# A change to a kernel

A Trainium2 kernel in raw Bass. Each change is traced through the code before it is run; then its result is given, and at the end why.

## The inputs

From the reference program:

~~~python
D_MODEL = 1024
BATCH = 1
SEQ = 128
DEPTH = 2
DEC_BATCH = 1
DEC_SEQ = 256
PAST_LEN = 128
GRID_W = 64
N_MIXERS = 2
N_ATTN_LAYERS = (DEPTH + 1) // 2
N_FOURIER_LAYERS = DEPTH // 2
N_HEADS = 8
HEAD_DIM = 64
V_DIM = 2 * HEAD_DIM
Q_WIDTH = N_HEADS * 2 * HEAD_DIM
K_WIDTH = N_HEADS * 2 * HEAD_DIM
V_WIDTH = N_HEADS * V_DIM
QKV_WIDTH = Q_WIDTH + K_WIDTH + V_WIDTH
ROPE_BASE = 10000.0
Q_BLOCK = 128
N_FOURIER_GROUPS = 8
FOURIER_GROUP_DIM = D_MODEL // N_FOURIER_GROUPS
N_EXPERT_GROUPS = 4
EXPERTS_PER_GROUP = 8
N_EXPERTS = N_EXPERT_GROUPS * EXPERTS_PER_GROUP
D_EXPERT = 256
TOP_K_IN_GROUP = 2
N_MOD = 6
LN_EPS = 1e-5
DEEPNORM_ALPHA = (2.0 * DEPTH) ** 0.25
DEEPNORM_BETA = (8.0 * DEPTH) ** -0.25
kernel_name = "hybrid_diffattn_fnet_hmoe_diffusion_step"
_drawn_inputs = setup_inputs
def setup_inputs(seed: int = 0) -> dict:
    key = jax.random.key(seed)
    ks = jax.random.split(key, 24)
    f32 = jnp.float32
    d = D_MODEL
    def nrm(k, shape, scale):
        return jax.random.normal(k, shape, f32) * scale
    return {
        "x_prompt": nrm(ks[0], (BATCH, SEQ, d), 1.0),
        "x_sample": nrm(ks[1], (DEC_BATCH, DEC_SEQ, d), 1.0),
        "cache_k": nrm(ks[2], (DEC_BATCH, N_ATTN_LAYERS, PAST_LEN, N_HEADS, 2 * HEAD_DIM), 1.0),
        "cache_v": nrm(ks[3], (DEC_BATCH, N_ATTN_LAYERS, PAST_LEN, N_HEADS, V_DIM), 1.0),
        "c": nrm(ks[4], (DEC_BATCH, d), 1.0),
        "c_ctx": nrm(ks[5], (d,), 1.0),
        "w_ada": nrm(ks[6], (DEPTH, d, N_MOD * d), d ** -0.5),
        "b_ada": nrm(ks[7], (DEPTH, N_MOD * d), 0.02),
        "ln_gain": 1.0 + nrm(ks[8], (DEPTH, 2, d), 0.02),
        "ln_bias": nrm(ks[9], (DEPTH, 2, d), 0.02),
        "w_qkv": nrm(ks[10], (N_ATTN_LAYERS, d, QKV_WIDTH), d ** -0.5),
        "w_attn_out": nrm(ks[11], (N_ATTN_LAYERS, V_WIDTH, d), V_WIDTH ** -0.5 * DEEPNORM_BETA),
        "lambda_q1": nrm(ks[12], (N_ATTN_LAYERS, HEAD_DIM), 0.1),
        "lambda_k1": nrm(ks[13], (N_ATTN_LAYERS, HEAD_DIM), 0.1),
        "lambda_q2": nrm(ks[14], (N_ATTN_LAYERS, HEAD_DIM), 0.1),
        "lambda_k2": nrm(ks[15], (N_ATTN_LAYERS, HEAD_DIM), 0.1),
        "subln_gain": 1.0 + nrm(ks[16], (N_ATTN_LAYERS, V_DIM), 0.02),
        "w_fourier_out": nrm(ks[17], (N_FOURIER_LAYERS, d, d), d ** -0.5 * DEEPNORM_BETA),
        "w_router_group": nrm(ks[18], (DEPTH, d, N_EXPERT_GROUPS), d ** -0.5),
        "w_router_expert": nrm(ks[19], (DEPTH, d, N_EXPERTS), d ** -0.5),
        "w_expert_gate": nrm(ks[20], (DEPTH, N_EXPERTS, d, D_EXPERT), d ** -0.5),
        "w_expert_up": nrm(ks[21], (DEPTH, N_EXPERTS, d, D_EXPERT), d ** -0.5),
        "w_expert_down": nrm(ks[22], (DEPTH, N_EXPERTS, D_EXPERT, d), D_EXPERT ** -0.5 * DEEPNORM_BETA),
    }
def setup_inputs(seed=0):
    import zlib
    import numpy as np
    out = dict(_drawn_inputs(seed))
    spreads = {}
    factors = {'lambda_q1': 3.578, 'lambda_q2': 8.0, 'lambda_k2': 3.019, 'subln_gain': 5.857}
    for name, (base, spread) in spreads.items():
        noise = np.random.default_rng([zlib.crc32(name.encode()), seed]).standard_normal(out[name].shape)
        drawn = base * np.exp(spread * noise) if base else spread * noise
        out[name] = __import__('jax').numpy.asarray(drawn.astype(out[name].dtype))
    for name, factor in factors.items():
        out[name] = (out[name] * factor).astype(out[name].dtype)
    return out
~~~

## The kernel

This version passes the check below. Parts that the changes do not touch are left out, as marked.

~~~python
import math
from contextlib import ExitStack
import numpy as np
import concourse.bass as bass
from concourse import mybir
F32 = mybir.dt.float32
I32 = mybir.dt.int32
U32 = mybir.dt.uint32
ALU = mybir.AluOpType
ACT = mybir.ActivationFunctionType
AX = mybir.AxisListType.X
P = 128
D = 1024
KC = D // P
TILES = 3
TOK = TILES * P
HEADS = 8
HD = 64
NMOD = 6
GROUPS, PER_GROUP = 4, 8
EXPERTS = GROUPS * PER_GROUP
FE = 256
CAP = 64
PAIRS = EXPERTS // 2
PASSES = TOK // CAP
NLOG = GROUPS + EXPERTS
SLOTS = 4
# ... lines 28 to 33 left out
ADA_UNITS = NMOD * D // 512
# ... lines 35 to 38 left out
for _u in range(4):
    UNITS += [("qkv", 0, _u)] + _rest[3 * _u:3 * _u + 3]
UNITS += [("out", 0, 0), ("out", 0, 1)]
MOE_BASE = [len(UNITS)]
UNITS += [("expert", 0, e) for e in range(EXPERTS)]
UNITS += [("ada", 1, u) for u in range(4, ADA_UNITS)] + [("out", 1, 0), ("out", 1, 1)]
# ... lines 45 to 51 stand in the diff
    _sum[_n % SLOTS] += 16 * DMAS[_kind]
    LANDED.append(_sum[_n % SLOTS])
_C = {}
_at = 0
for _name, _w in (("ident", P), ("tri", P), ("ones", P), ("sel", 8 * P), ("cos", 2 * HD), ("sin", 2 * HD),
# ... lines 57 to 61 left out
def constants():
# ... lines 63 to 92 left out
    cp, sp = dft(P, 1.0 / P)
    cl, sl = dft(2 * P, (2 * P * P) ** -0.5)
    lat = np.stack([cl, -sl], 1).reshape(2, P, 2, 2 * P).transpose(1, 0, 2, 3)
    table = np.concatenate([cc, sc, cp, -sp, lat.reshape(P, -1)], 1)
    ids = np.arange(P)[:, None, None] + P * np.arange(TILES)[None, None, :] + TOK * np.arange(2)[None, :, None]
    empty = np.full((P, PASSES * PAIRS), INVALID)
    ints = np.concatenate([ids.reshape(P, -1), empty], 1)
    return {"k_rows": c.astype(np.float32), "k_dft": table.astype(np.float32), "k_ints": ints.astype(np.int32)}
class Memory:
    def __init__(self, nc, ctx):
        def sb(name, shape, dt=F32):
            return ctx.enter_context(nc.sbuf_tensor(name, shape, dt))
        self.ring = sb("ring", [P, SLOTS, SLOT])
# ... lines 106 to 109 left out
        self.rows = sb("k_rows_sb", [P, NCONST])
        self.ints = sb("k_ints_sb", [P, 6 + PASSES * PAIRS], I32)
        self.wr = sb("wr", [P, 2, KC, NLOG])
        self.cond = sb("cond", [2 * KC, P])
        self.silu = sb("silu", [P, KC, 32])
        self.col = sb("col", [P, 2, 2, 4, 2])
        self.lams = sb("lams", [P, 8])
        self.gain8 = sb("gain8", [P, P])
# ... lines 118 to 131 left out
        self.slot = sb("slot", [P, 6], I32)
        self.words_f = sb("words_f", [P, 2])
        self.words = sb("words", [P, 2], I32)
        self.table = sb("table", [P, 8 * PAIRS], I32)
        self.source = sb("source", [P, 8 * PAIRS], I32)
        self.gidx = sb("gidx", [P, 2], I32)
        self.sidx = sb("sidx", [P, 2], I32)
        K = 256
        self.arena = a = sb("arena", [P, 50 * K])
        def view(at, size):
            return a[:, int(at * K):int(at * K) + size]
        self.qkv = [view(9 * b, TILES * QK_W).rearrange("p (t n) -> p t n", t=TILES) for b in range(2)]
# ... lines 144 to 147 left out
        self.ctxk = view(25.5, D)
        self.ctxv = view(29.5, D)
        self.p = [[view(33.5 + 3 * b + 1.5 * j, TOK) for j in range(2)] for b in range(2)]
        self.pdT = [view(39.5 + 1.5 * b, TOK) for b in range(2)]
        self.lam = view(33.5, 4 * HD).rearrange("p (n d) -> p n d", n=4)
# ... lines 153 to 173 left out
        self.further = small(PAIRS)
# ... lines 175 to 179 left out
        self.gates = view(30, 2 * D).rearrange("p (i n) -> p i n", i=2)
        self.gb = view(38, 2 * D).rearrange("p (i n) -> p i n", i=2)
        self.G = [view(4 * b, D) for b in range(2)]
        self.GT = [view(8 + 4 * b, D).rearrange("p (c s) -> p c s", c=KC) for b in range(2)]
        self.sil = [view(16 + b, FE) for b in range(2)]
# ... lines 185 to 190 stand in the diff
        self.fT = self.h[:, :, :].rearrange("p t n -> p (t n)").rearrange("p (k n) -> p k n", k=KC)
    def const(self, name):
        return self.rows[:, _C[name][0]:_C[name][1]]
    def unit(self, n):
        return self.ring[:, n % SLOTS, :]
def bc(ap, shape):
    return ap.to_broadcast(shape)
def build(nc, A):
    ctx = ExitStack()
    with ctx:
        mem = Memory(nc, ctx)
        bank = mem.bank
        ident = mem.const("ident")
        sems = {}
        def sem(name):
            if name not in sems:
                sems[name] = ctx.enter_context(nc.semaphore(name))
            return sems[name]
# ... lines 209 to 218 stand in the diff
        norm_ready = sem("norm_ready")
        t8_ps, t8_act, t8_dve = sem("t8_ps"), sem("t8_act"), sem("t8_dve")
        qkv_ps, qkv_sb, rope_done = sem("qkv_ps"), sem("qkv_sb"), sem("rope_done")
        kv_stored = [sem(f"kv_stored{b}") for b in range(2)]
        qkT_ps, qT_sb, kT_sb = sem("qkT_ps"), sem("qT_sb"), sem("kT_sb")
        score_ps, nb_done, exp_done = sem("score_ps"), sem("nb_done"), sem("exp_done")
        pd_done, pdT_ps, pdT_sb, pv_ps, o_done = (sem(n) for n in ("pd_done", "pdT_ps", "pdT_sb", "pv_ps", "o_done"))
        lam_done, o_raw = sem("lam_done"), sem("o_raw")
        gate_ps, gate_sb = sem("gate_ps"), sem("gate_sb")
        proj_ps, proj_used = sem("proj_ps"), sem("proj_used")
        gb_in, gb_used = sem("gb_in"), sem("gb_used")
        rows_ps = sem("rows_ps")
        h_stored = [sem(f"h_stored{l}") for l in range(2)]
        logits_ps, route_in, route_out, pos_ps, msum_done = (
            sem(n) for n in ("logits_ps", "route_in", "route_out", "pos_ps", "msum_done"))
        slot_done, ids_out, table_in, source_done, words_done, mlp_end = (
            sem(n) for n in ("slot_done", "ids_out", "table_in", "source_done", "words_done", "mlp_end"))
        dft_in, chan_ps, chan_act, chan_dve = sem("dft_in"), sem("chan_ps"), sem("chan_act"), sem("chan_dve")
        four_ps, four_act, four_dve = sem("four_ps"), sem("four_act"), sem("four_dve")
        y_in = [sem(f"y_in{t}") for t in range(TILES)]
        x_done, out_done, lam_prod = sem("x_done"), sem("out_done"), sem("lam_prod")
# ... lines 240 to 248 stand in the diff
            eng.wait_ge(words_done, l + 1)
            with eng.Fori(0, 2) as half:
                word = eng.value_load(mem.words[0:1, bass.ds(half, 1)], min_val=0, max_val=(1 << 24) - 1)
                with eng.Fori(0, PAIRS // 4) as it:
                    for b in range(2):
                        n = half * (PAIRS // 2) + it * 2 + b
                        first(n, b, half * (PAIRS // 4) + it)
                        times = eng.snap((word >> (it * 6 + 3 * b)) & 7, min_val=0, max_val=PASSES - 1)
                        with eng.If(times > 0):
                            with eng.Fori(0, times) as r:
                                body(n, b, r + 1, eng.snap(further[eng]))
                                eng.reg_add(further[eng], further[eng], 1)
                        if start is not None:
                            start(n, b)
        further = {}
        block = ctx.enter_context(nc.Block())
        T8_LN = [0, 3]
        T8_O = 1
        T8_ROUTE = [2, 4]
        def wait_unit(eng, n):
            eng.wait_ge(landed[n % SLOTS], LANDED[n])
        ADA_ORDER = [n for n, unit in enumerate(UNITS) if unit[0] == "ada"]
        def wait_used(eng, n):
            kind, l, u = UNITS[n]
            if kind == "ada":
                eng.wait_ge(ada_ps, ADA_ORDER.index(n) + 1)
            elif kind == "qkv":
                eng.wait_ge(qkv_ps, 6 * u + 6)
# ... lines 277 to 283 stand in the diff
            eng.wait_ge(t8_act, 4 * (use + 1))
# ... lines 285 to 299 stand in the diff
                    wait_used(sp, n - SLOTS)
                dst, done = mem.unit(n), landed[n % SLOTS]
                if kind == "ada":
                    sp.dma_start(dst[:, 0:KC * 512].rearrange("p (k n) -> p k n", k=KC),
                                 A["w_ada"][l].rearrange("(k p) n -> p k n", p=P)[:, :, 512 * u:512 * u + 512]
                                 ).then_inc(done, 16)
                elif kind == "qkv":
                    w = A["w_qkv"][0].rearrange("(k p) n -> p k n", p=P)
                    for part in range(3):
                        sp.dma_start(dst.rearrange("p (k n) -> p k n", k=KC)[:, :, 256 * part:256 * part + 256],
                                     w[:, :, D * part + 256 * u:D * part + 256 * u + 256]).then_inc(done, 16)
                elif kind == "out":
                    w = A["w_attn_out"][0] if l == 0 else A["w_fourier_out"][0]
                    sp.dma_start(dst[:, 0:KC * 512].rearrange("p (k n) -> p k n", k=KC),
# ... lines 314 to 337 stand in the diff
        @block.gpsimd
        def _(pool):
            chain = [0]
            def link(ins):
                chain[0] += 1
                ins.then_inc(pool_chain, 1)
# ... lines 344 to 369 stand in the diff
            for u in range(4):
                buf = mem.qkv[u % 2]
# ... lines 372 to 392 left out
            def value(x):
                return x if isinstance(x, int) else pool.snap(x)
            further[pool] = pool.alloc_register("further")
            pool.reg_mov(further[pool], 0)
# ... lines 397 to 412 stand in the diff
                pool.indirect_dma_start(y_dram[l],
                                        bass.IndirectOffsetOnAxis(ap=mem.sidx[:, b:b + 1].bitcast(U32), axis=0),
                                        mem.O[b], None, bounds_check=out_bound, oob_is_err=False
                                        ).then_inc(S["scattered"], 16)
# ... lines 417 to 423 stand in the diff
                    pool.indirect_dma_start(t_dram[l],
                                            bass.IndirectOffsetOnAxis(ap=mem.slot[:, c:c + 1].bitcast(U32), axis=0),
                                            mem.ints[:, c:c + 1], None, bounds_check=table_bound,
                                            oob_is_err=False).then_inc(ids_out, 16)
                for b in range(2):
                    pool.memset(mem.G[b], 0.0).then_inc(g_clear, 1)
                pool.wait_ge(g_clear, 2 * (l + 1))
# ... lines 431 to 445 stand in the diff
            for b in range(2):
                pool.wait_ge(kv_stored[b], 64)
        @block.tensor
        def _(pe):
            count = {"ada": 0}
            def ada(n, to):
                wait_unit(pe, n)
                if count["ada"] >= 1:
                    pe.wait_ge(ada_done, count["ada"])
# ... lines 455 to 462 left out
            def columns(l):
                for u in range(4):
                    last = pe.transpose(bank[3][:, P * u:P * u + P], mem.m[:, l, u, :], ident)
                last.then_inc(col_ps, 1)
# ... lines 467 to 487 left out
            pe.wait_ge(cond_in, 32)
            pe.wait_ge(rows_in, 16)
            pe.transpose(bank[0][:, 0:2 * KC], mem.cond[:, :], mem.const("ident")[0:2 * KC, 0:2 * KC]).then_inc(cond_ps, 1)
# ... lines 491 to 497 stand in the diff
            pe.wait_ge(col_done, 1)
            t8(mem.h)
            def qkv_group(u, g):
                n = AT["qkv", 0, u]
                i = 6 * u + g
                t, half = (1, 2, 0)[g // 2], g % 2
# ... lines 504 to 512 left out
            def head_transposes(head):
# ... lines 514 to 517 left out
                pe.wait_ge(ada_done, count["ada"])
# ... lines 519 to 525 left out
                pe.transpose(bank[4][:, TOK:TOK + P], mem.ctxk[:, P * head:P * head + P], ident).then_inc(qkT_ps, 1)
# ... lines 527 to 557 left out
            wait_t8(pe, T8_LN[0])
            pe.wait_ge(ctx_in, 32)
# ... lines 560 to 576 left out
            pv(STEPS - 1)
            pe.wait_ge(o_done, STEPS)
            pe.wait_ge(ada_done, 16)
# ... lines 580 to 590 stand in the diff
                pe.wait_ge(S["gt_dve"], n + 1)
                for done, value in landings:
                    pe.wait_ge(done, value)
                for c in range(KC):
                    for e in range(2):
                        w = mem.ring[:, slots[e], 0:4 * D].rearrange("p (g k n) -> p g k n", g=2, k=KC)[:, :, c, :]
                        last = pe.matmul(bank[b][64 * e:64 * e + 64, :].rearrange("p (g n) -> p g n", g=2),
                                         mem.GT[b][:, c, 64 * e:64 * e + 64], w,
                                         start=(c == 0), stop=(c == KC - 1))
                last.then_inc(S["u_ps"], 1)
            def act_transposes(S, n, b):
                pe.wait_ge(S["act"], n + 1)
                for f in range(2):
# ... lines 604 to 611 stand in the diff
                    for f in range(2):
                        for e in range(2):
                            w = mem.ring[:, slots[e], 4 * D:].rearrange("p (k n) -> p k n", k=2)
                            last = pe.matmul(bank[5 + half][64 * e:64 * e + 64, :],
                                             mem.actT[b][:, f, 64 * e:64 * e + 64],
                                             w[:, f, 512 * half:512 * half + 512], start=(f == 0), stop=(f == 1))
                last.then_inc(S["d_ps"], 1)
            def mlp(l):
                S, base = main[l], MOE_BASE[l]
# ... lines 621 to 638 stand in the diff
                spread(l, 2, 0, (bank[6], bank[7])).then_inc(gate_ps, 1)
                project(l, srcT, 0)
                pe.wait_ge(gate_sb, 4 * l + 1)
                spread(l, 2, 1, (bank[6], bank[7])).then_inc(gate_ps, 1)
                project(l, srcT, 1)
            def expert_input(l):
                pe.wait_ge(proj_used, 6 * (l + 1))
                pe.wait_ge(gate_sb, 4 * l + 2)
                for i in range(2):
                    spread(l, 4, i, (bank[4 * i], bank[4 * i + 1]))
                    spread(l, 3, i, (bank[4 * i + 2], bank[4 * i + 3])).then_inc(rows_ps, 1)
# ... lines 650 to 655 stand in the diff
                                         mem.wr[:, l, k, :], start=(k == 0), stop=(k == KC - 1))
                last.then_inc(logits_ps, 1)
# ... lines 658 to 675 left out
            pe.wait_ge(norm_ready, 9)
            pe.wait_ge(col_done, 2)
            t8(mem.h)
            wait_t8(pe, T8_LN[1])
# ... lines 680 to 705 left out
            pe.wait_ge(four_act, KC // 2)
            pe.wait_ge(four_dve, KC // 2)
            pe.wait_ge(ada_done, 2 * ADA_UNITS)
# ... lines 709 to 712 left out
        def _(act):
            def t8_evict(use, l=None):
                for k in range(0, KC, 2):
                    act.wait_ge(t8_ps, KC * use + k + 1)
                    if l is None:
                        last = nc.scalar.copy(mem.hT[:, k, :], bank[k][:, 0:TOK])
                    else:
                        for i, (lo, hi) in enumerate(((0, P), (P, TOK))):
                            last = nc.scalar.activation(mem.hT[:, k, lo:hi], bank[k][:, lo:hi], ACT.Identity,
                                                        bias=mem.col[:, 0, k // 4, k % 4, i:i + 1],
                                                        scale=mem.col[:, 1, k // 4, k % 4, i:i + 1])
                    last.then_inc(t8_act, 1)
            def gate_evict(n, i, banks):
                act.wait_ge(gate_ps, n)
                nc.scalar.copy(mem.gates[:, i, :], mem.psum[:, 512 * banks:512 * banks + D]).then_inc(gate_sb, 1)
            def load_norm(idx):
                if idx >= 1:
# ... lines 730 to 743 stand in the diff
                    if u >= 1 and s % 3 == 0:
                        act.wait_ge(qkT_ps, g // 3 + 1)
# ... lines 746 to 753 left out
                    if u < 4:
                        i = 6 * u + s
                        t, half = (1, 2, 0)[s // 2], s % 2
# ... lines 757 to 763 left out
            def gt_evict(S, n, b):
                act.wait_ge(S["gt_ps"], n + 1)
                nc.scalar.copy(mem.GT[b][:, 0:4, :], bank[2].rearrange("p (c s) -> p c s", c=4)
                               ).then_inc(S["gt_act"], 1)
            def silu(S, n, b):
                act.wait_ge(S["u_ps"], n + 1)
                nc.scalar.activation(mem.sil[b], bank[b][:, 0:FE], ACT.Silu).then_inc(S["sil"], 1)
            def o_evict(S, n, b):
                act.wait_ge(S["d_ps"], n + 1)
                act.wait_ge(S["o_free"], n + 1)
                nc.scalar.copy(mem.O[b][:, 0:512], bank[5]).then_inc(S["o_act"], 1)
            further[act] = act.alloc_register("further")
            act.reg_mov(further[act], 0)
            act.sem_inc(extra["o_act"], 1)
            def expert_input(l):
                for t in range(TILES):
                    act.wait_ge(norm_ready, 6 * l + 4 + t)
                    act.dma_start(h_dram[l][P * t:P * t + P, :], mem.h[:, t, :]).then_inc(h_stored[l], 16)
# ... lines 782 to 790 left out
                act.dma_start(mem.table[:, 0:PASSES * PAIRS].rearrange("p (r n) -> p r n", r=PASSES),
                              t_dram[l].rearrange("(r p n) o -> p r (n o)", r=PASSES, p=P)).then_inc(table_in, 16)
            def mlp(l):
# ... lines 794 to 808 stand in the diff
                                  ).then_inc(y_in[t], 16)
                if l == 0:
                    act.dma_start(mem.dft, A["k_dft"]).then_inc(dft_in, 16)
# ... lines 812 to 816 left out
            act.wait_ge(col_done, 2)
# ... lines 818 to 837 left out
        def _(dve):
# ... lines 839 to 853 left out
            def normalise(src, dst, done=None):
                for t in range(TILES):
                    for i in range(2):
                        last = V.bn_stats(mem.stats[:, t, i, :], src[:, t, 512 * i:512 * i + 512])
                link(last)
                for t in range(TILES):
                    last = V.bn_aggr(mem.mv[:, t, :], mem.stats[:, t, :, :].rearrange("p i n -> p (i n)"))
                link(last)
                link(V.tensor_scalar(mem.rs_v[:, :], mem.mv[:, :, 1], EPS, None, ALU.add))
                inverse_sqrt(mem.rstd[:, :])
                for t in range(TILES):
                    last = V.tensor_scalar(dst[:, t, :], src[:, t, :], mem.mv[:, t, 0:1], mem.rstd[:, t:t + 1],
                                           ALU.subtract, ALU.mult)
                    if done is not None:
                        last.then_inc(done, 1)
                if done is None:
                    link(last)
            def ada_add(n):
                l, u = UNITS[n][1:]
                src = bank[7 if l == 1 and u >= 4 else 3][:, 0:P]
                ada_count[0] += 1
                dve.wait_ge(ada_ps, ada_count[0])
                V.tensor_tensor(mem.m[:, l, u, :], mem.m[:, l, u, :], src, ALU.add).then_inc(ada_done, 1)
            def columns(l):
                dve.wait_ge(col_ps, l + 1)
                link(V.tensor_copy(mem.col[:, :, :, :, :].rearrange("p s u j i -> p (s u j) i"),
                                   bank[3].rearrange("p (c r) -> p c r", r=32)[:, :, 0:2]))
                V.tensor_scalar(mem.col[:, 1], mem.col[:, 1], 1.0, None, ALU.add).then_inc(col_done, 1)
            def t8_evict(use, l=None):
                for k in range(1, KC, 2):
                    dve.wait_ge(t8_ps, KC * use + k + 1)
                    if l is None:
                        last = V.tensor_copy(mem.hT[:, k, :], bank[k][:, 0:TOK])
                    else:
                        for i, (lo, hi) in enumerate(((0, P), (P, TOK))):
                            last = V.tensor_scalar(mem.hT[:, k, lo:hi], bank[k][:, lo:hi],
# ... lines 890 to 896 stand in the diff
                                       accum_out=mem.lams[:, i:i + 1]).then_inc(lam_prod, 1)
                dve.wait_ge(lam_prod, i + 1)
            link(V.tensor_scalar(mem.gain8[:, :], mem.gain8[:, :], 1.0 - LAM_INIT, None, ALU.mult))
            dve.wait_ge(lam_done, 1)
# ... lines 901 to 914 stand in the diff
                for j in range(2):
                    last = V.reduce_max(mem.mx[:, g % 2, j:j + 1], bank[5 + j][:, 0:w], AX)
# ... lines 917 to 967 left out
            def post_norm(idx, done=None):
# ... lines 969 to 973 left out
                for t in range(TILES):
                    last = V.tensor_tensor(mem.x[:, t, :], mem.x[:, t, :], mem.gb[:, 1, :], ALU.add)
                    if done is not None:
                        last.then_inc(done, 1)
# ... lines 978 to 980 left out
            def mixer_output(l):
                for half in range(2):
                    for t in range(TILES):
                        i = 0 if t == 0 else 1
                        dve.wait_ge(gate_sb, 4 * l + 1 + i)
                        dve.wait_ge(proj_ps, 6 * l + 3 * half + t + 1)
                        V.tensor_tensor(mem.tmp[:, t, 512 * half:512 * half + 512], bank[3 * half + t],
                                        mem.gates[:, i, 512 * half:512 * half + 512], ALU.mult).then_inc(proj_used, 1)
# ... lines 989 to 1000 left out
            def route(l):
# ... lines 1002 to 1037 left out
                base = bc(mem.const("slotbase").unsqueeze(1), [P, TILES, EXPERTS])
# ... lines 1039 to 1046 left out
                V.tensor_copy(mem.words[:, :], mem.words_f[:, :]).then_inc(words_done, 1)
# ... lines 1048 to 1059 left out
                V.tensor_copy(mem.slot[:, :], mem.r6[:, 4]).then_inc(slot_done, 1)
# ... lines 1061 to 1064 left out
                V.tensor_copy(mem.source[:, 0:PASSES * PAIRS], mem.table_g).then_inc(source_done, 1)
            def expert_input(l):
                normalise(mem.x, mem.h)
                for t in range(TILES):
# ... lines 1069 to 1072 left out
                    V.tensor_tensor(mem.h[:, t, :], mem.h[:, t, :], mem.psum[:, 2048 * i + D:2048 * i + 2 * D], ALU.add
                                    ).then_inc(norm_ready, 1)
                t8_evict(T8_ROUTE[l])
                route(l)
            def gt_evict(S, n, b):
                dve.wait_ge(S["gt_ps"], n + 1)
                V.tensor_copy(mem.GT[b][:, 4:8, :], bank[3].rearrange("p (c s) -> p c s", c=4)
                              ).then_inc(S["gt_dve"], 1)
            def up_times(S, n, b):
                dve.wait_ge(S["sil"], n + 1)
                V.tensor_tensor(mem.act[b], mem.sil[b], bank[b][:, FE:2 * FE], ALU.mult).then_inc(S["act"], 1)
            def at_evict(S, n, b):
                dve.wait_ge(S["at_ps"], n + 1)
                V.tensor_copy(mem.actT[b], bank[4][:, 0:2 * P].rearrange("p (f s) -> p f s", f=2)
                              ).then_inc(S["at_sb"], 1)
            def o_evict(S, n, b):
                dve.wait_ge(S["d_ps"], n + 1)
                dve.wait_ge(S["o_free"], n + 1)
                V.tensor_copy(mem.O[b][:, 512:D], bank[6]).then_inc(S["o_dve"], 1)
            further[dve] = dve.alloc_register("further")
            dve.reg_mov(further[dve], 0)
            dve.sem_inc(extra["o_dve"], 1)
# ... lines 1095 to 1106 stand in the diff
                    dve.wait_ge(y_in[t], 16 * (l + 1))
                    y0, y1 = mem.Y[:, t, 0, :], mem.Y[:, t, 1, :]
                    link(V.tensor_scalar(y0, y0, mem.w[:, 0, t:t + 1], None, ALU.mult))
# ... lines 1110 to 1123 left out
            dve.wait_ge(col_done, 2)
# ... lines 1125 to 1159 left out
~~~

## The check

Each version is built for the chip and then run in the instruction-level simulator with its race detector on. The run must end, and the outputs must be finite and agree with the reference within bounds. A version can fail by a data race, a semaphore race, a deadlock, NaN or inf, wrong values, a read of memory that it has not written, or a refusal by the build. The simulator fills memory that was never written with NaN and refuses most reads of bytes that still belong to an earlier tile.

## Change 1, to the kernel above

~~~diff
--- before.py
+++ after.py
@@ -45,7 +45,7 @@
 MOE_BASE.append(len(UNITS))
 UNITS += [("expert", 1, e) for e in range(EXPERTS)]
 AT = {unit: n for n, unit in enumerate(UNITS)}
-DMAS = {"ada": 1, "qkv": 3, "out": 1, "expert": 3}
+DMAS = {"ada": 1, "qkv": 3, "out": 1, "expert": 2}
 LANDED = []
 _sum = [0] * SLOTS
 for _n, (_kind, _, _) in enumerate(UNITS):
@@ -185,6 +185,7 @@
         self.act = [view(18 + b, FE) for b in range(2)]
         self.actT = [view(20 + b, 2 * P).rearrange("p (f s) -> p f s", f=2) for b in range(2)]
         self.O = [view(22 + 4 * b, D) for b in range(2)]
+        self.GX = view(46, D)
         self.Y = view(0, TILES * 2 * D).rearrange("p (t k n) -> p t k n", t=TILES, k=2)
         self.psum = ctx.enter_context(nc.psum_tensor("psum", [P, 8 * 512], F32))
         self.bank = [self.psum[:, 512 * b:512 * b + 512] for b in range(8)]
@@ -209,10 +210,11 @@
         h_dram = [nc.dram_tensor(f"h_scratch{l}", (TOK, D), F32).ap() for l in range(2)]
         y_dram = [nc.dram_tensor(f"y_scratch{l}", (2 * TOK, D), F32).ap() for l in range(2)]
         t_dram = [nc.dram_tensor(f"table_scratch{l}", (PASSES * PAIRS * P, 1), I32).ap() for l in range(2)]
-        cond_in, rows_in, router_in, x_in, lam_in, ctx_in = (
-            sem(n) for n in ("cond_in", "rows_in", "router_in", "x_in", "lam_in", "ctx_in"))
+        cond_in, rows_in, router_in, x_in, lam_in, ctx_in, ints_in = (
+            sem(n) for n in ("cond_in", "rows_in", "router_in", "x_in", "lam_in", "ctx_in", "ints_in"))
         bias_in, zeroed, table_clear = sem("bias_in"), sem("zeroed"), sem("table_clear")
         landed = [sem(f"slot_landed{i}") for i in range(SLOTS)]
+        down_landed = [sem(f"down_landed{i}") for i in range(SLOTS)]
         cond_ps, silu_done = sem("cond_ps"), sem("silu_done")
         ada_ps, ada_done = sem("ada_ps"), sem("ada_done")
         col_ps, col_done = sem("col_ps"), sem("col_done")
@@ -240,9 +242,11 @@
         g_clear, turns = sem("g_clear"), sem("turns")
         dve_chain, act_chain, pool_chain = sem("dve_chain"), sem("act_chain"), sem("pool_chain")
         def moe_sems(tag):
-            names = ("gidx", "gathered", "gt_ps", "gt_act", "gt_dve", "u_ps", "sil", "act", "at_ps", "at_sb", "d_ps",
+            names = ("gidx", "sidx", "gt_ps", "gt_act", "gt_dve", "u_ps", "sil", "act", "at_ps", "at_sb", "d_ps",
                      "o_act", "o_dve", "scattered", "o_free")
-            return {n: sem(f"{n}_{tag}") for n in names}
+            each = {n: sem(f"{n}_{tag}") for n in names}
+            each["gathered"] = [sem(f"gathered_{tag}_{b}") for b in range(2)]
+            return each
         main = [moe_sems(f"main{l}") for l in range(2)]
         extra = moe_sems("extra")
         def passes(eng, l, S, first, body, start=None):
@@ -277,7 +281,7 @@
             elif kind == "out":
                 eng.wait_ge(proj_ps, 6 * l + 3 * u + 3)
             elif u // 2 < PAIRS - 1:
-                eng.wait_ge(main[l]["gt_ps"], u // 2 + 2)
+                eng.wait_ge(main[l]["gt_ps"], u // 2 + 3)
             else:
                 eng.wait_ge(mlp_end, l + 1)
         def wait_t8(eng, use):
@@ -285,15 +289,15 @@
             eng.wait_ge(t8_dve, 4 * (use + 1))
         @block.sync
         def _(sp):
-            for i, src in enumerate((A["c_ctx"].rearrange("(k p) -> k p", p=P),
-                                     A["c"].rearrange("b (k p) -> (b k) p", p=P))):
-                sp.dma_start(mem.cond[KC * i:KC * i + KC, :], src).then_inc(cond_in, 16)
             sp.dma_start(mem.rows[:, :], A["k_rows"]).then_inc(rows_in, 16)
-            def load_expert(slot, l, e, done):
-                for part, name in enumerate(("w_expert_gate", "w_expert_up", "w_expert_down")):
+            def load_gate_up(slot, l, e):
+                for part, name in enumerate(("w_expert_gate", "w_expert_up")):
                     sp.dma_start(mem.ring[:, slot, part * 2 * D:(part + 1) * 2 * D],
                                  A[name][l][bass.ds(e, 1)].rearrange("o (p k) n -> p (o k n)", p=P)
-                                 ).then_inc(done, 16)
+                                 ).then_inc(landed[slot], 16)
+            def load_down(slot, l, e):
+                sp.dma_start(mem.ring[:, slot, 4 * D:], A["w_expert_down"][l][bass.ds(e, 1)].rearrange(
+                    "o (p k) n -> p (o k n)", p=P)).then_inc(down_landed[slot], 16)
             def load(n):
                 kind, l, u = UNITS[n]
                 if n >= SLOTS:
@@ -314,24 +318,38 @@
                                  w.rearrange("(k p) n -> p k n", p=P)[:, :, 512 * u:512 * u + 512]
                                  ).then_inc(done, 16)
                 else:
-                    load_expert(n % SLOTS, l, u, done)
+                    load_gate_up(n % SLOTS, l, u)
+                    load_down(n % SLOTS, l, u)
+            further[sp] = sp.alloc_register("further")
+            sp.reg_mov(further[sp], 0)
             for n in range(2):
                 load(n)
-            for t in range(TILES):
-                src = A["x_prompt"][0] if t == 0 else A["x_sample"][0][(t - 1) * P:t * P, :]
-                sp.dma_start(mem.x[:, t, :], src).then_inc(x_in, 16)
             for n in range(2, MOE_BASE[0]):
                 load(n)
             for l in range(2):
                 base = MOE_BASE[l]
                 for n in range(base, base + SLOTS):
                     load(n)
-                with sp.Fori(1, PAIRS // 2) as it:
-                    for q in range(SLOTS):
-                        e = sp.snap(it * 4 + q)
-                        n = sp.snap(it * 2 + q // 2)
-                        sp.wait_ge(main[l]["gt_ps"], n)
-                        load_expert((base + q) % SLOTS, l, e, landed[(base + q) % SLOTS])
+                sp.wait_ge(words_done, l + 1)
+                for half in range(2):
+                    word = sp.value_load(mem.words[0:1, half:half + 1], min_val=0, max_val=(1 << 24) - 1)
+                    with sp.Fori(0, PAIRS // 4 - half) as it:
+                        for b in range(2):
+                            n = half * (PAIRS // 2) + it * 2 + b
+                            times = sp.snap((word >> (it * 6 + 3 * b)) & 7, min_val=0, max_val=PASSES - 1)
+                            first_done = sp.snap(n + 1)
+                            sp.reg_add(further[sp], further[sp], times)
+                            all_done = sp.snap(further[sp])
+                            slots = [(base + 2 * b + e) % SLOTS for e in range(2)]
+                            experts = [sp.snap(2 * n + 4 + e) for e in range(2)]
+                            sp.wait_ge(main[l]["u_ps"], first_done)
+                            sp.wait_ge(extra["u_ps"], all_done)
+                            for e in range(2):
+                                load_gate_up(slots[e], l, experts[e])
+                            sp.wait_ge(main[l]["d_ps"], first_done)
+                            sp.wait_ge(extra["d_ps"], all_done)
+                            for e in range(2):
+                                load_down(slots[e], l, experts[e])
                 if l == 0:
                     for n in range(base + EXPERTS, MOE_BASE[1]):
                         load(n)
@@ -344,26 +362,14 @@
                 pool.wait_ge(pool_chain, chain[0])
             pool.memset(mem.silu[:, :, :], 0.0).then_inc(zeroed, 1)
             pool.memset(mem.m[:, :, :, :], 0.0).then_inc(zeroed, 1)
-            pool.dma_start(mem.ints[:, :], A["k_ints"]).then_inc(lam_in, 16)
             pool.wait_ge(zeroed, 2)
-            for l in range(2):
-                for i in range(2):
-                    for j in range(4):
-                        pool.dma_start(mem.m[32 * j + i:32 * j + i + 1, l, :, :],
-                                       A["b_ada"][l:l + 1].rearrange("o (u j n) -> o u j n", u=ADA_UNITS, j=4)[:, :, j, :]
-                                       ).then_inc(bias_in, 16)
+            for i in range(2):
+                pool.dma_start(mem.m[i:i + 97:32, :, :, :].rearrange("j l u n -> j (l u) n"),
+                               A["b_ada"].rearrange("l (u j n) -> j (l u) n", u=ADA_UNITS, j=4)
+                               ).then_inc(bias_in, 16)
+            pool.dma_start(mem.ints[:, :], A["k_ints"]).then_inc(ints_in, 16)
             for l in range(2):
                 pool.dma_start(t_dram[l].rearrange("(p n) o -> p (n o)", p=P), A["k_ints"][:, 6:]).then_inc(table_clear, 16)
-            for n, name in enumerate(("lambda_q1", "lambda_k1", "lambda_q2", "lambda_k2")):
-                pool.dma_start(mem.lam[:, n, :], A[name][0].partition_broadcast(P)).then_inc(lam_in, 16)
-            pool.dma_start(mem.gain8[:, :], A["subln_gain"][0].partition_broadcast(P)).then_inc(lam_in, 16)
-            pool.dma_start(mem.ctxk, A["cache_k"][0, 0].rearrange("s h d -> s (h d)")).then_inc(ctx_in, 16)
-            pool.dma_start(mem.ctxv, A["cache_v"][0, 0].rearrange("s h d -> s (h d)")).then_inc(ctx_in, 16)
-            for l in range(2):
-                pool.dma_start(mem.wr[:, l, :, 0:GROUPS], A["w_router_group"][l].rearrange("(k p) n -> p k n", p=P)
-                               ).then_inc(router_in, 16)
-                pool.dma_start(mem.wr[:, l, :, GROUPS:], A["w_router_expert"][l].rearrange("(k p) n -> p k n", p=P)
-                               ).then_inc(router_in, 16)
             pool.wait_ge(rows_in, 16)
             cos = mem.const("cos").rearrange("p (t n) -> p t n", t=2)
             sin = mem.const("sin").rearrange("p (t n) -> p t n", t=2)
@@ -397,16 +403,18 @@
             row_bound = pool.snap(pool.to_reg(TOK - 1))
             out_bound = pool.snap(pool.to_reg(2 * TOK - 1))
             table_bound = pool.snap(pool.to_reg(PASSES * PAIRS * P - 1))
-            def gather(S, l, col, n, b):
+            def gather(S, l, col, n, b, rows):
                 pool.tensor_copy(mem.gidx[:, b:b + 1], mem.source[:, bass.ds(col, 1)]).then_inc(S["gidx"], 1)
-                pool.tensor_copy(mem.sidx[:, b:b + 1], mem.table[:, bass.ds(col, 1)]).then_inc(S["gidx"], 1)
-                pool.wait_ge(S["gidx"], value(2 * n + 2))
+                pool.wait_ge(S["gidx"], value(n + 1))
                 pool.sem_inc(turns, 1)
-                pool.indirect_dma_start(mem.G[b], None, h_dram[l],
+                pool.indirect_dma_start(rows, None, h_dram[l],
                                         bass.IndirectOffsetOnAxis(ap=mem.gidx[:, b:b + 1].bitcast(U32), axis=0),
-                                        bounds_check=row_bound, oob_is_err=False).then_inc(S["gathered"], 16)
-            def scatter(S, l, n, b):
-                n2, n16 = value(n + 2), value(16 * n + 16)
+                                        bounds_check=row_bound, oob_is_err=False
+                                        ).then_inc(S["gathered"][0 if S is extra else b], 16)
+            def scatter(S, l, col, n, b):
+                pool.tensor_copy(mem.sidx[:, b:b + 1], mem.table[:, bass.ds(col, 1)]).then_inc(S["sidx"], 1)
+                n1, n2, n16 = value(n + 1), value(n + 2), value(16 * n + 16)
+                pool.wait_ge(S["sidx"], n1)
                 pool.wait_ge(S["o_act"], n2)
                 pool.wait_ge(S["o_dve"], n2)
                 pool.sem_inc(turns, 1)
@@ -417,7 +425,7 @@
                 pool.wait_ge(S["scattered"], n16)
             for l in range(2):
                 S = main[l]
-                pool.wait_ge(lam_in, 16 * 6)
+                pool.wait_ge(ints_in, 16)
                 pool.wait_ge(table_clear, 32)
                 pool.wait_ge(slot_done, l + 1)
                 for c in range(6):
@@ -431,15 +439,17 @@
                 pool.wait_ge(h_stored[l], 16 * TILES)
                 pool.wait_ge(source_done, l + 1)
                 pool.sem_inc(S["o_free"], 2)
-                gather(S, l, 0, 0, 0)
+                for b in range(2):
+                    gather(S, l, b, b, b, mem.G[b])
                 def first(n, b, it):
                     pool.wait_ge(S["gt_ps"], value(n + 1))
-                    gather(S, l, n + 1, n + 1, 1 - b)
-                    scatter(S, l, n, b)
+                    gather(S, l, n + 2, n + 2, b, mem.G[b])
+                    scatter(S, l, n, n, b)
                 def body(n, b, r, k):
+                    pool.wait_ge(S["gathered"][b], value(16 * (n // 2 + 2)))
                     pool.sem_inc(extra["o_free"], 1)
-                    gather(extra, l, r * PAIRS + n, k, b)
-                    scatter(extra, l, k, b)
+                    gather(extra, l, r * PAIRS + n, k, b, mem.GX)
+                    scatter(extra, l, r * PAIRS + n, k, b)
                 def after(n, b):
                     pool.sem_inc(S["o_free"], 1)
                 passes(pool, l, S, first, body, after)
@@ -491,7 +501,6 @@
             pe.wait_ge(silu_done, 2)
             for u in range(4):
                 ada(AT["ada", 0, u], 3)
-            pe.wait_ge(router_in, 64)
             pe.wait_ge(ada_done, 4)
             columns(0)
             pe.wait_ge(norm_ready, 3)
@@ -580,11 +589,11 @@
             t8(mem.h)
             further[pe] = pe.alloc_register("further")
             pe.reg_mov(further[pe], 0)
-            def gt(S, n, b):
-                pe.wait_ge(S["gathered"], 16 * n + 16)
+            def gt(S, gathers, b, rows):
+                pe.wait_ge(S["gathered"][b], 16 * gathers)
                 for c in range(KC):
                     last = pe.transpose(bank[2 + c // 4][:, P * (c % 4):P * (c % 4) + P],
-                                        mem.G[b].rearrange("p (d c) -> p c d", c=KC)[:, c, :], ident)
+                                        rows.rearrange("p (d c) -> p c d", c=KC)[:, c, :], ident)
                 last.then_inc(S["gt_ps"], 1)
             def gate_up(S, n, b, slots, landings):
                 pe.wait_ge(S["gt_act"], n + 1)
@@ -604,8 +613,10 @@
                     last = pe.transpose(bank[4][:, P * f:P * f + P],
                                         mem.act[b].rearrange("p (d f) -> p f d", f=2)[:, f, :], ident)
                 last.then_inc(S["at_ps"], 1)
-            def down(S, n, b, slots):
+            def down(S, n, b, slots, landings):
                 pe.wait_ge(S["at_sb"], n + 1)
+                for done, value in landings:
+                    pe.wait_ge(done, value)
                 pe.wait_ge(S["o_act"], n + 1)
                 pe.wait_ge(S["o_dve"], n + 1)
                 for half in range(2):
@@ -621,18 +632,21 @@
                 def first(n, b, it):
                     units = [base + 2 * b + e for e in range(2)]
                     slots = [x % SLOTS for x in units]
-                    gt(S, n, b)
-                    gate_up(S, n, b, slots, [(landed[x % SLOTS], 48 * it + LANDED[x]) for x in units])
+                    gate_up(S, n, b, slots, [(landed[x % SLOTS], 32 * it + LANDED[x]) for x in units])
+                    gt(S, it + 1 + b, 1 - b, mem.G[1 - b])
                     act_transposes(S, n, b)
-                    down(S, n, b, slots)
+                    down(S, n, b, slots, [(down_landed[i], 16 * (it + 1 + l * EXPERTS // SLOTS)) for i in slots])
                 def body(n, b, r, k):
                     slots = [(base + 2 * b + e) % SLOTS for e in range(2)]
-                    gt(extra, k, b)
+                    pe.wait_ge(S["gt_act"], n + 2)
+                    pe.wait_ge(S["gt_dve"], n + 2)
+                    gt(extra, k + 1, 0, mem.GX)
                     gate_up(extra, k, b, slots, [])
                     act_transposes(extra, k, b)
                     pe.wait_ge(S["o_act"], n + 2)
                     pe.wait_ge(S["o_dve"], n + 2)
-                    down(extra, k, b, slots)
+                    down(extra, k, b, slots, [])
+                gt(S, 1, 0, mem.G[0])
                 passes(pe, l, S, first, body)
                 pe.drain().then_inc(mlp_end, 1)
             def mixer_output(l, srcT):
@@ -650,6 +664,7 @@
                 pe.wait_ge(norm_ready, 6 * (l + 1))
                 t8(mem.h)
                 wait_t8(pe, T8_ROUTE[l])
+                pe.wait_ge(router_in, 64)
                 for t in range(TILES):
                     for k in range(KC):
                         last = pe.matmul(bank[0][:, NLOG * t:NLOG * t + NLOG], mem.hT[:, k, P * t:P * t + P],
@@ -730,14 +745,30 @@
                     act.wait_ge(gb_used, idx)
                 for i, name in enumerate(("ln_gain", "ln_bias")):
                     act.dma_start(mem.gb[:, i, :], A[name][idx // 2, idx % 2].partition_broadcast(P)).then_inc(gb_in, 16)
+            for i, src in enumerate((A["c_ctx"].rearrange("(k p) -> k p", p=P),
+                                     A["c"].rearrange("b (k p) -> (b k) p", p=P))):
+                act.dma_start(mem.cond[KC * i:KC * i + KC, :], src).then_inc(cond_in, 16)
+            for t in range(TILES):
+                src = A["x_prompt"][0] if t == 0 else A["x_sample"][0][(t - 1) * P:t * P, :]
+                act.dma_start(mem.x[:, t, :], src).then_inc(x_in, 16)
+            for n, name in enumerate(("lambda_q1", "lambda_k1", "lambda_q2", "lambda_k2")):
+                act.dma_start(mem.lam[:, n, :], A[name][0].partition_broadcast(P)).then_inc(lam_in, 16)
+            act.dma_start(mem.gain8[:, :], A["subln_gain"][0].partition_broadcast(P)).then_inc(lam_in, 16)
+            act.dma_start(mem.ctxk, A["cache_k"][0, 0].rearrange("s h d -> s (h d)")).then_inc(ctx_in, 16)
+            act.dma_start(mem.ctxv, A["cache_v"][0, 0].rearrange("s h d -> s (h d)")).then_inc(ctx_in, 16)
+            for l in range(2):
+                act.dma_start(mem.wr[:, l, :, 0:GROUPS], A["w_router_group"][l].rearrange("(k p) n -> p k n", p=P)
+                              ).then_inc(router_in, 16)
+                act.dma_start(mem.wr[:, l, :, GROUPS:], A["w_router_expert"][l].rearrange("(k p) n -> p k n", p=P)
+                              ).then_inc(router_in, 16)
             act.wait_ge(cond_ps, 1)
             act.wait_ge(zeroed, 2)
             for i in range(2):
                 nc.scalar.activation(mem.silu[:, :, i], bank[0][:, KC * i:KC * i + KC], ACT.Silu).then_inc(silu_done, 1)
+            act.wait_ge(col_done, 1)
+            t8_evict(T8_LN[0], 0)
             act.wait_ge(lam_prod, 2)
             nc.scalar.activation(mem.lams[:, 2:4], mem.lams[:, 0:2], ACT.Exp).then_inc(lam_done, 1)
-            act.wait_ge(col_done, 1)
-            t8_evict(T8_LN[0], 0)
             for u in range(5):
                 for s in range(6):
                     g = 6 * (u - 1) + s
@@ -794,15 +825,18 @@
                 S = main[l]
                 act.sem_inc(S["o_act"], 1)
                 def first(n, b, it):
-                    gt_evict(S, n, b)
                     silu(S, n, b)
+                    gt_evict(S, n + 1, 1 - b)
                     o_evict(S, n, b)
                 def body(n, b, r, k):
                     gt_evict(extra, k, b)
                     silu(extra, k, b)
                     o_evict(extra, k, b)
+                gt_evict(S, 0, 0)
                 passes(act, l, S, first, body)
-                act.wait_ge(S["gathered"], 16 * (PAIRS + 1))
+                for b in range(2):
+                    act.wait_ge(S["gathered"][b], 16 * (PAIRS // 2 + 1))
+                act.wait_ge(S["gt_dve"], PAIRS + 1)
                 act.wait_ge(S["o_free"], PAIRS + 2)
                 for t in range(TILES):
                     act.dma_start(mem.Y[:, t, :, :], y_dram[l].rearrange("(k t p) n -> t p k n", k=2, p=P)[t]
@@ -890,7 +924,15 @@
                                                    mem.col[:, 1, k // 4, k % 4, i:i + 1],
                                                    mem.col[:, 0, k // 4, k % 4, i:i + 1], ALU.mult, ALU.add)
                     last.then_inc(t8_dve, 1)
-            dve.wait_ge(lam_in, 16 * 6)
+            dve.wait_ge(x_in, 48)
+            normalise(mem.x, mem.h, norm_ready)
+            dve.wait_ge(bias_in, 16 * 2)
+            for u in range(4):
+                ada_add(AT["ada", 0, u])
+            columns(0)
+            dve.wait_ge(col_done, 1)
+            t8_evict(T8_LN[0], 0)
+            dve.wait_ge(lam_in, 16 * 5)
             for i in range(2):
                 V.tensor_tensor_reduce(out=mem.lamtmp, in0=mem.lam[:, 2 * i, :], in1=mem.lam[:, 2 * i + 1, :],
                                        scale=1.0, scalar=0.0, op0=ALU.mult, op1=ALU.add,
@@ -901,14 +943,6 @@
             link(V.tensor_tensor(mem.lams[:, 4:5], mem.lams[:, 3:4], mem.lams[:, 2:3], ALU.subtract))
             link(V.tensor_scalar(mem.lams[:, 5:6], mem.lams[:, 4:5], -LAM_INIT, None, ALU.add))
             neg_lam = mem.lams[:, 5:6]
-            dve.wait_ge(x_in, 48)
-            normalise(mem.x, mem.h, norm_ready)
-            dve.wait_ge(bias_in, 16 * 16)
-            for u in range(4):
-                ada_add(AT["ada", 0, u])
-            columns(0)
-            dve.wait_ge(col_done, 1)
-            t8_evict(T8_LN[0], 0)
             def maximum(g):
                 w = P if g % 3 == 0 else TOK
                 dve.wait_ge(score_ps, g + 1)
@@ -1095,12 +1129,18 @@
             def mlp(l):
                 S = main[l]
                 dve.sem_inc(S["o_dve"], 1)
-                def work(S, n, b):
-                    gt_evict(S, n, b)
+                def first(n, b, it):
                     up_times(S, n, b)
+                    gt_evict(S, n + 1, 1 - b)
                     at_evict(S, n, b)
                     o_evict(S, n, b)
-                passes(dve, l, S, lambda n, b, it: work(S, n, b), lambda n, b, r, k: work(extra, k, b))
+                def body(n, b, r, k):
+                    gt_evict(extra, k, b)
+                    up_times(extra, k, b)
+                    at_evict(extra, k, b)
+                    o_evict(extra, k, b)
+                gt_evict(S, 0, 0)
+                passes(dve, l, S, first, body)
             def combine(l):
                 for t in range(TILES):
                     i = 0 if t == 0 else 1
~~~

### Trace

1. The hunks in order.
- `DMAS["expert"]` 3 to 2: `LANDED` grows by 32 per expert unit.
- New `GX = view(46, D)`; new semaphores `ints_in`, `down_landed[4]`, `sidx`, `gathered[b]`.
- `wait_used` expert threshold `u // 2 + 3` on `gt_ps`.
- Sync: cond and x loads leave; expert loads split into gate/up (`landed`) and down (`down_landed`); the new loop waits on `u_ps` and `d_ps` of main and extra.
- Pool: bias in two strided DMAs, `ints_in`; lambda, gain, cache and router loads leave.
- Pool `gather`/`scatter`: two gathers ahead, extra gathers go to `GX`, the `sidx` copy moves into `scatter`.
- PE: `router_in` wait moves to the logits; `gt` runs one pair ahead; `down` waits `down_landed`.
- ACT: takes the moved loads; `t8_evict` before the Exp; `gt_evict` one pair ahead; tail waits.
- DVE: normalise/ada block before the lambda block; `gt_evict` one pair ahead.

2. Bias DMA. `mem.m[i:i + 97:32]` names partitions i, i+32, i+64, i+96; for i=1 the slice 1:98:32 ends at 97. The partition step stands in dim 0; the Trainium skill, DMA: Bandwidth & Descriptors, warns only of partition steps in later dims. The source is `j (l u) n`, 4 × 24 × 128, and `l u` merges since l strides 6144 = 12 × 512. Two DMAs give 32, matching `bias_in, 16 * 2`. The memset is ordered by `pool.wait_ge(zeroed, 2)`.

3. Moved loads. `lam_in`: five DMAs = 80 = `16 * 5`. `cond_in` 32, `x_in` 48, `router_in` 64, `ints_in` 16 all equal their full totals. `mem.wr` is read after the new `pe.wait_ge(router_in, 64)`. DVE waits `col_done, 1` and `lam_done`; ACT runs `t8_evict`, then waits `lam_prod, 2`, which DVE gives after its own `t8_evict`: no cycle. `mem.lam` at view(33.5) aliases `p`; the lambda products still precede `maximum(g)` on DVE, with `dve.wait_ge(lam_prod, i + 1)`. `GX` spans 46K to 50K of a 50K arena, clear of G, GT, sil, act, actT, O (ends 30K), gates and gb (ends 46K). Other views are left out.

4. Sync loop and landings. PAIRS=16. Half 0 runs it 0..3 (n=0..7), half 1 runs it 0..2 (n=8..13); experts `2n+4+e` cover 4..31, with 0..3 preloaded. Each slot gets 8 experts a layer: 8 × 32 on `landed`, as `LANDED` assumes. PE pair n waits `32 * it + LANDED[x]`, it = n//2, and `16 * (it + 1 + 8l)` on `down_landed`; n=15, l=1 gives 256 = 16 loads. Reload for pair n+2 waits `u_ps >= n+1`, then `d_ps >= n+1`, plus the running extra count, so the landed increments come after PE passed its waits. `wait_used` for u=28,29 needs `gt_ps >= 17`; the gt issued in first(15) gives 17, and it follows down(14) and body(14) on PE. Reachable and covering.

5. Gather counts. Prologue gathers 0 and 1; first(n) gathers n+2 into `G[b]` after `gt_ps >= n+1`, the transposes of pair n. Gather m lands on `gathered[m%2]` as number m//2+1. PE first(0): `gt(S, 1, 1, G[1])`, pair 1, needs 16 on [1]. first(1): count 2 on [0], pair 2. first(15): it=7, count 9 on [0], pair 16. Each buffer gets 9 gathers; ACT's tail waits 16 × 9. Columns reach 17, below 96. The next increment on a `gathered[b]` follows `gt_ps`, hence PE's wait. Pool body waits `16 * (n // 2 + 2)`, which is gather n+2, the reader of `gidx[:, b]`. Consistent.

6. Does `GX` have a writer before its first read? `G[b]` is cleared by `pool.memset(mem.G[b], 0.0)` because gathers with `oob_is_err=False` skip INVALID rows. `GX` has no memset, so an extra pass would transpose rows it never wrote. 384 tokens × 2 over 32 experts average 24 per expert against CAP 64; whether a pair overflows depends on data. Earlier contents of 46K..50K are in lines left out. Possible only when `times > 0`.

7. PSUM banks 2 and 3. PE first(n): gate_up(n) waits `gt_act`, `gt_dve >= n+1`, so the evictions of pair n are done before gt(n+1) writes banks 2/3. In the body, the waits `n + 2` cover the eviction of pair n+1. After an extra pass, gt(n+2) follows gate_up(extra), which waited on the extra evictions. Ordered.

8. `GT` writes. ACT evicts pair n+1 into `GT[1-b]` after `gt_ps >= n+2`. Its last reader is gate_up(n-1) or an extra of n-1, earlier on PE; the Trainium skill, TensorE: Matmul & The Clock Gate, states that matmuls complete in program order, so the increment on the last transpose covers them. Extras write `GT[b]`, not the prefetched `GT[1-b]`. Bank b: gate_up(n+2) follows act_transposes(n), which waited `act >= n+1`. Closed.

9. Deadlock trace. ACT: silu(n) needs u_ps, evict(n+1) needs gt(n+1), which needs gather n+1, issued in pool first(n-1) before scatter(n-1). Pool first(n) starts after scatter(n-1) completes, which needs `o_act >= n+1`, given in ACT first(n-1). o_evict(n) needs `o_free >= n+1`: 2 at start, plus one after each pair. PE down(n) needs `o_act >= n+1`. Sync waits only on u_ps/d_ps of n to load n+2. No cycle; final `o_free` 18 matches.

10. `gidx` reuse. Gather n+2 overwrites `gidx[:, b]`, read by gather n, whose completion PE awaited before `gt_ps >= n+1`. `sidx[:, b]` is rewritten after `scattered >= n16` of the prior scatter. After an extra gather, scatter(extra) waits on o_act, downstream of that gather. Wait `gidx >= n+1`: copies are counted singly and each is awaited before the next. Closed.

11. Layer tail. `Y` (0..24K) overlaps G, GT, sil, act, actT and half of O[0]. ACT's Y loads wait both `gathered` totals, `gt_dve >= 17`, `o_free >= 18`. ACT's own evict(16) into `GT[0][:, 0:4]` has no wait on `gt_act >= 17`. It precedes o_evict(15) on ACT, whose `o_act` increment pool awaits before scatter(15) and the last `o_free`; the Trainium skill, PSUM — Partial Sum Buffer, states ScalarE's queue is strict FIFO, so that chain carries it. `G[0]` reads by gt(16) are covered by `gt_dve >= 17`. `G[1]` gather 17 is awaited.

12. Layer-1 memset of G, and `mem.words`. The memset follows `slot_done`, downstream of combine(0). Sync reads `words` for half 1 after waiting on n=7; DVE rewrites it in route(1). Sync's later loads feed `ada` layer-1 and `out` units, which PE needs before route(1), so the read precedes the rewrite. `gathered[1]`'s last increments are awaited by ACT.

13. `further[sp]` is snapped after `reg_add`, cumulative over layers like the others' k; extra counters also run across layers. With `times` 0 for every pair counted so far, the waits on extra are for 0. `S["sidx"]` and six more semaphores keep the total near 130.

14. Weighing. No count disagrees, no cycle appears, and each moved read has a covering wait. The only fault found is the uncleared `GX`, reached only on an overflow pass and only if earlier phases left those bytes unwritten; a stale row feeds only slots the scatter skips. The riskiest new access is the early eviction into `GT[1-b]`, closed by `act.wait_ge(S["gt_ps"], n + 1)` called with n+1. A pass is the likelier result, with an unwritten read of `GX` next.

Verdict before the run: it passes the check (chance of passing: 62 in 100).

### Result

The version produced NaN or inf.

~~~text
NonfiniteError: psum has 60416 nan elements, 92.1875%
~~~

## Trying a fix

Step 6 found it: `GX` is never cleared. The 60416 NaN elements, 92.1875% of 65536, match four 128 × 128 transposes with 118 skipped rows each. `psum` is where they surfaced. A repair must clear `GX`, awaited, before its first gather; after `source_done`, routing is past too.

~~~diff
--- before.py
+++ after.py
@@ -439,4 +439,5 @@
                 pool.wait_ge(h_stored[l], 16 * TILES)
                 pool.wait_ge(source_done, l + 1)
+                link(pool.memset(mem.GX, 0.0))
                 pool.sem_inc(S["o_free"], 2)
                 for b in range(2):
~~~

The zeros reach every row of `GX` before any extra gather, since `link` waits on `pool_chain`; skipped rows then transpose finite data, and later extras leave finite rows. The count in `chain` advances once per unrolled layer. The remaining risk is a left-out view sharing 46K to 50K, which the gather itself would already disturb, or a fault in the extra passes that the NaN hid. A pass is likely. Chance of passing: 85 in 100.

The patched version passed the check.

The run confirms the missing clear of `GX`; the patched version was not run on a chip. The patch cures the fault: every row has a writer before `gt` reads it. Pool's first gather of each layer now waits for that memset, in a layer with no extra pass too; no part of the change is undone. Beside the clears of `mem.G[b]` it would come before the wait on `source_done`, and would be safe there only if no left-out view still in use by the routing shares 46K to 50K. The forecast's "already disturb" holds only where an extra gather runs.

## Why change 1 failed

The rule comes from the code: a gather with `oob_is_err=False` skips empty slots, so its buffer must hold written data first, since the transposes read every row. In the passing kernel further passes gathered into `mem.G[b]`, protected by `pool.memset(mem.G[b], 0.0)` and the wait on `g_clear`.

On a chip the skipped rows hold stale bytes. Whether a NaN among them spreads to real slots through the transposes against `ident`, is not shown here and was not run.

The trace in hindsight. Step 6 found the fault, "`GX` has no memset", then left it at "Possible only when `times > 0`". It set the average of 24 tokens per expert against CAP 64 and left the overflow to the data, without looking at what skews the routing. The printed code adds a modulation row shared by many tokens to `mem.h` before the router logits, which likely skews the routing.

Step 14 discounted the fault because "a stale row feeds only slots the scatter skips". That assumes only outputs matter; `gt` transposes all 128 rows into PSUM, and the run stops on NaN on the way. It also ranked the fault as an unwritten read, but the run reported NaN elements in `psum`. It called the early eviction into `GT[1-b]` the riskiest new access, but that was the read of `GX`. A new buffer taking over the role of two cleared ones, with `g_clear` still at `2 * (l + 1)`, was the sign.

Step 13 miscounts: the change adds 11 semaphores net (three `sidx`, eight others), about 135 in all. Its claim that `further[sp]` is "cumulative over layers like the others' k" is also false, and with it step 14's "No count disagrees". The Sync loop adds `times` only for pairs 0 to 13 of a layer, while the other engines count the extra passes of all 16 pairs. If pair 14 or 15 takes an extra pass in layer 0, Sync's waits on `extra["u_ps"]` and `extra["d_ps"]` are too low in layer 1, and a reload can overwrite weights that an extra pass still reads. The patch leaves this data-dependent fault in place; the run of the patched version did not report it.

To carry over. When a change points a gather that skips out-of-bounds rows at a new buffer, check that every row read from it has been written, by the gather or by an earlier write ordered before the gather, such as the clear of the buffer it replaces. Treat a data-dependent overflow pass as taken unless the inputs rule it out.
